# A change to a kernel

A Trainium2 kernel in Tile for eight cores. Each change is traced through the code before it is run; then its result is given, and at the end why.

## The inputs

From the reference program:

~~~python
D_MODEL = 1024
BATCH = 1
SEQ = 512
DEPTH = 2
CHUNK = 64
Q_BLOCK = 128
HEAD_DIM = 64
ROPE_THETA = 10000.0
NORM_EPS = 1e-6
SB_HEADS = 8
SB_WIDTH = SB_HEADS * HEAD_DIM
SW_HEADS = 8
SW_KV_HEADS = 2
SW_WINDOW = 128
SW_WINDOW_CHUNKS = SW_WINDOW // CHUNK
SW_WIDTH = SW_HEADS * HEAD_DIM
SW_KV_WIDTH = SW_KV_HEADS * HEAD_DIM
DF_HEADS = 4
DF_WIDTH = DF_HEADS * 2 * HEAD_DIM
N_BRANCH = 3
IN_SPLIT_WIDTHS = (SB_WIDTH, SB_WIDTH, SB_WIDTH, SB_WIDTH,
                   SW_WIDTH, SW_KV_WIDTH, SW_KV_WIDTH, SW_WIDTH,
                   DF_WIDTH, DF_WIDTH, DF_WIDTH, DF_WIDTH,
                   N_BRANCH * D_MODEL)
IN_WIDTH = sum(IN_SPLIT_WIDTHS)
kernel_name = "hybrid_stickbreak_swa_sink_diffattn_adaln"
_drawn_inputs = setup_float32
def setup_float32(seed: int = 0) -> dict:
    key = jax.random.key(0)
    ks = jax.random.split(key, 20)
    def nrm(k, shape, std):
        return jax.random.normal(k, shape, jnp.float32) * std
    return {
        "x": nrm(ks[0], (BATCH, SEQ, D_MODEL), 1.0),
        "c": nrm(ks[1], (BATCH, D_MODEL), 1.0),
        "norm_gain": 1.0 + nrm(ks[2], (DEPTH, D_MODEL), 0.01),
        "w_ada": nrm(ks[3], (DEPTH, D_MODEL, 3 * D_MODEL), 0.5 * D_MODEL ** -0.5),
        "b_ada": nrm(ks[4], (DEPTH, 3 * D_MODEL), 0.02),
        "w_in": nrm(ks[5], (DEPTH, D_MODEL, IN_WIDTH), D_MODEL ** -0.5),
        "sinks": nrm(ks[6], (DEPTH, SW_HEADS), 0.5),
        "lambda_q1": nrm(ks[7], (DEPTH, HEAD_DIM), 0.1),
        "lambda_k1": nrm(ks[8], (DEPTH, HEAD_DIM), 0.1),
        "lambda_q2": nrm(ks[9], (DEPTH, HEAD_DIM), 0.1),
        "lambda_k2": nrm(ks[10], (DEPTH, HEAD_DIM), 0.1),
        "df_subln_gain": 1.0 + nrm(ks[11], (DEPTH, 2 * HEAD_DIM), 0.01),
        "w_sb_out": nrm(ks[12], (DEPTH, SB_WIDTH, D_MODEL), SB_WIDTH ** -0.5),
        "w_sw_out": nrm(ks[13], (DEPTH, SW_WIDTH, D_MODEL), SW_WIDTH ** -0.5),
        "w_df_out": nrm(ks[14], (DEPTH, DF_WIDTH, D_MODEL), DF_WIDTH ** -0.5),
        "w_out": nrm(ks[15], (DEPTH, D_MODEL, D_MODEL), D_MODEL ** -0.5),
        "final_gain": 1.0 + nrm(ks[16], (D_MODEL,), 0.01),
    }
def setup_float32(seed=0):
    import zlib
    import numpy as np
    out = dict(_drawn_inputs(seed))
    spreads = {}
    factors = {'norm_gain': 8.0,
     'b_ada': 3.63,
     'sinks': 8.0,
     'lambda_q1': 8.0,
     'lambda_k1': 8.0,
     'lambda_q2': 8.0,
     'lambda_k2': 8.0,
     'df_subln_gain': 8.0,
     'final_gain': 5.725}
    for name, (base, spread) in spreads.items():
        noise = np.random.default_rng([zlib.crc32(name.encode()), seed]).standard_normal(out[name].shape)
        drawn = base * np.exp(spread * noise) if base else spread * noise
        out[name] = __import__('jax').numpy.asarray(drawn.astype(out[name].dtype))
    for name, factor in factors.items():
        out[name] = (out[name] * factor).astype(out[name].dtype)
    return out
def setup_inputs():
    return {k: jnp.asarray(v).astype(jnp.bfloat16) for k, v in setup_float32(0).items()}
~~~

## The kernel

This version passes the check below. Parts that the changes do not touch are left out, as marked.

~~~python
import math
import numpy as np
import ml_dtypes
from concourse import mybir, bass
AF = mybir.ActivationFunctionType
ALU = mybir.AluOpType
AX = mybir.AxisListType
BF = mybir.dt.bfloat16
F32 = mybir.dt.float32
FH = mybir.dt.float16
NEG = -1.0e30
EPS = 1e-6
SYNC = mybir.DependencyInfo(mybir.DependencyClass.Sync, mybir.DependencyReason.DATA)
def input_shard_spec():
    a = ("core_a", "core_b", "hbm")
    return {"w_ada": (None, None, a), "b_ada": (None, a)}
def _tables():
# ... lines 18 to 22 left out
    rope = np.concatenate([cos, sin], axis=1)
    ident = np.eye(128, dtype=np.float32)
# ... lines 25 to 32 left out
    ntri = -(k[:, None] > k[None, :]).astype(np.float32)
    nones = -np.ones((128, 128), np.float32)
    sbm = np.where(k[:, None] >= k[None, :], NEG, 0.0).astype(np.float32)
    mq = np.zeros((128, 128), np.float32)
    for g in range(2):
        mq[g * 64 + 0, 0:64] = 1.0
        mq[g * 64 + 1, 64:128] = 1.0
    consts = np.concatenate([ident, prot, ntri, nones, sbm, mq, -ident], axis=1)
    mk = np.zeros((2, 128, 768), np.float32)
    for par in range(2):
        A = par
        B = 3 - par
        for g in range(2):
            for c in range(2):
                r = g * 64 + c
                mk[par, r, 128 * A + 64 * (c + 1):256] = NEG
                mk[par, r, 256 + 128 * B + 64 * (c + 1):] = NEG
    mk = np.concatenate([mk[0], mk[1]], axis=1)
    bf = ml_dtypes.bfloat16
    pair = np.zeros((128, 128), np.float32)
    for i in range(128):
        pair[i, i % 64] = 1.0
        pair[i, 64 + i % 64] = 1.0
    f32c = np.concatenate([pair, prot, ident], axis=1).astype(np.float32)
    return rope.astype(np.float32), ident.astype(np.float16), consts.astype(bf), mk.astype(bf), f32c
def kernel(tc, ins, outs):
    nc = tc.nc
    V, S, G, T, SP = nc.vector, nc.scalar, nc.gpsimd, nc.tensor, nc.sync
    out = outs[0]
    pid = nc.partition_id()
    par = pid % 2
    head = pid // 2
    kvh = pid // 4
    rope_np, idh_np, consts_np, mk_np, f32_np = _tables()
    rope_d = nc.inline_tensor(rope_np, name="rope_c")
    consts_d = nc.inline_tensor(consts_np, name="consts_c")
    mk_d = nc.inline_tensor(mk_np, name="mk_c")
    f32_d = nc.inline_tensor(f32_np, name="f32_c")
    idh_d = nc.inline_tensor(idh_np, name="idh_c")
    x_in = ins["x"]
    w_in = ins["w_in"]
    import contextlib
    with contextlib.ExitStack() as es:
        P1 = es.enter_context(tc.sbuf_pool(name="p1", bufs=1))
        WK = es.enter_context(tc.sbuf_pool(name="wk", bufs=1))
        PS = es.enter_context(tc.psum_pool(name="ps", bufs=1))
        def t1(name, shape, dt=FH):
            return P1.tile(shape, dt, name=name, tag=name)
        def wk(name, shape, dt=FH, bufs=1, tag=None):
            return WK.tile(shape, dt, name=name, tag=tag or name, bufs=bufs)
        def bank(kind, bufs, dt=F32, cols=512):
            return PS.tile([128, cols], dt, name=kind, tag=kind, bufs=bufs)
        def pj(dt=F32, cols=512):
            return bank("pj", 3, dt, cols)
        def sb():
            return bank("sb", 3)
        def sc(dt=F32, cols=512):
            return bank("sc", 2, dt, cols)
        recent = []
        def load(dst, src, after=None, depth=None):
            d = SP.dma_start(out=dst, in_=src)
            if after is not None:
                tc.add_manual_dep(d.ins, after.ins.name, SYNC, reason="load order")
            if depth is not None and len(recent) >= depth:
# ... lines 97 to 103 stand in the diff
        proth = cons[:, 128:256]
        ntri = cons[:, 256:384]
        nones = cons[:, 384:512]
        sbm = cons[:, 512:640]
# ... lines 108 to 115 stand in the diff
        WM = [t1(f"wm_{l}", [128, 8, 3, 128], BF) for l in range(2)]
        WSS = [t1(f"wss_{l}", [128, 8, 128], BF) for l in range(2)]
        WDF = [t1(f"wdf_{l}", [128, 4, 128], BF) for l in range(2)]
        WO = [P1.tile([128, 8, 1024], BF, name=f"wo_{l}", tag="wo") for l in range(2)]
        xall = WO[0][:, 0:4, :]
        f32c = t1("f32c", [128, 384], F32)
        pair = f32c[:, 0:128]
        prot = f32c[:, 128:256]
        idf = f32c[:, 256:384]
        rope = t1("rope", [128, 2, 512], F32)
        mk = t1("mk", [128, 768], BF)
        lamv = t1("lamv", [128, 4, 2, 64], BF)
        snk = t1("snk", [128, 2, 8], BF)
        dgn = t1("dgn", [128, 2], BF)
        xown_b = t1("xown_b", [128, 512], BF)
        fg = t1("fg", [128, 512], BF)
        modr = [t1(f"modr{l}", [128, 8, 3], F32) for l in range(2)]
        hnr = t1("hnr", [128, 8, 8, 64])
        hnl = t1("hnl", [128, 8, 8, 64])
        yr = t1("yr", [128, 8, 512])
        dr = t1("dr", [128, 8, 256])
        mr = t1("mr", [128, 8, 64])
# ... lines 138 to 144 stand in the diff
            inc = cc.remote_dma_broadcast_einops(dst, src, remote_sem=s, repeat="R p f -> S p R f")
            cc.wait_inc(s, inc, acquire=[dst])
        def a2a(dst, src):
            s = next(sems)
            inc = cc.remote_dma_broadcast_einops(dst, src, remote_sem=s, rearrange="R p S f -> S p R f")
            cc.wait_inc(s, inc, acquire=[dst])
        def load_ada(l, **kw):
            load(wada[l][:], ins["w_ada"][l].rearrange("(k p) f -> p k f", p=128), **kw)
        def win(l, dst, off, base, n, **kw):
            load(dst, w_in[l].rearrange("(k p) f -> p k f", p=128)[:, :, bass.ds(off + base, n)], **kw)
        def load_qk(l, **kw):
            win(l, W3[l][:, :, 0, 0, :], pid * 64, 0, 64, **kw)
            kw.pop("after", None)
            win(l, W3[l][:, :, 0, 1, :], pid * 64, 512, 64, **kw)
            win(l, WD[l][:, :, 1, :], head * 128, 3840, 128, **kw)
            win(l, WD[l][:, :, 0, :], head * 128, 3328, 128, **kw)
        def load_rest(l, **kw):
            win(l, W3[l][:, :, 1, 0, :], pid * 64, 2048, 64, **kw)
            win(l, W3[l][:, :, 1, 1, :], kvh * 64, 2560, 64, **kw)
            win(l, WV[l][:, :, 0:64], pid * 64, 1024, 64, **kw)
            win(l, WV[l][:, :, 64:128], kvh * 64, 2688, 64, **kw)
            win(l, WV[l][:, :, 128:256], head * 128, 4352, 128, **kw)
            win(l, W3[l][:, :, 2, 0, :], pid * 64, 1536, 64, **kw)
            win(l, W3[l][:, :, 2, 1, :], pid * 64, 2816, 64, **kw)
            win(l, WD[l][:, :, 2, :], head * 128, 4864, 128, **kw)
            for b in (2, 0, 1):
                win(l, WM[l][:, :, b, :], pid * 128, 5376 + b * 1024, 128, **kw)
        def load_branch(l, **kw):
            cols = bass.ds(pid * 128, 128)
            load(WDF[l][:], ins["w_df_out"][l].rearrange("(r p) f -> p r f", p=128)[:, :, cols], **kw)
            load(WSS[l][0:64], ins["w_sb_out"][l].rearrange("(r p) f -> p r f", p=64)[:, :, cols], **kw)
            load(WSS[l][64:128], ins["w_sw_out"][l].rearrange("(r p) f -> p r f", p=64)[:, :, cols], **kw)
        def load_wo(l, **kw):
# ... lines 178 to 191 stand in the diff
        G.memset(qks[0:64], 0.125)
        G.memset(qks[64:128], 1.0)
        vsh = t1("vsh", [128, 4, 64])
        G.memset(vsh[0:64, 0, :], 0.0)
        wz = t1("wz", [128, 512], BF)
        G.memset(wz[:], 0.0)
        def warm(n):
            ps = pj()
            for _ in range(n):
# ... lines 201 to 211 stand in the diff
        def modulation(l):
            ps = pj()
            for j in range(3):
                for k in range(8):
                    T.matmul(ps[:, 2 * j:2 * j + 2], lhsT=wada[l][:, k, 128 * j:128 * j + 128], rhs=cs[:, k, :],
                             start=(k == 0), stop=(k == 7))
            ms = t1(f"ms{l}", [128, 3], F32)
            pv = ps[:, 0:6].rearrange("p (j a) -> p j a", a=2)
            V.tensor_tensor(out=ms[:], in0=pv[:, :, 0], in1=bada[:, l, :], op=ALU.add)
            last = V.tensor_tensor(out=ms[:], in0=pv[:, :, 1], in1=ms[:], op=ALU.add)
            bcast(modr[l][:], ms[:])
            return last
        def scale_cols(l):
            V.scalar_tensor_tensor(out=scol[l][:], in0=mts[l][:, 8:16], scalar=1.0, in1=ng[:, l, :], op0=ALU.add, op1=ALU.mult)
        def gate_rows(l):
            gcb = wk("gcb", [128, 8, 64])
            V.tensor_scalar(gcb[:], mts[l][:, 16:24].unsqueeze(2).to_broadcast([128, 8, 64]), 0.25, None, op0=ALU.mult)
            ps = pj()
            for j in range(4):
                for h in range(2):
# ... lines 232 to 245 stand in the diff
            dgf = wk("dgf", [128, 128], F32)
            V.tensor_scalar(dgf[:], ident, rs4[:, b:b + 1], None, op0=ALU.mult)
            V.tensor_copy(dg[:, b, 0], dgf[:])
            V.tensor_tensor(out=dg[:, b, 1], in0=dgf[:], in1=dg[:, b, 0], op=ALU.subtract)
        xT = [bank(k, n) for k, n in (("sb", 3), ("sb", 3), ("sb", 3), ("sc", 2), ("sc", 2), ("pj", 3), ("pj", 3), ("pj", 3))]
        for t in range(8):
            for b in range(4):
                for i in range(2):
                    T.matmul(xT[t][:, 128 * b:128 * b + 128], lhsT=xall[:, b, 128 * t:128 * t + 128], rhs=dg[:, b, i],
                             start=(i == 0), stop=(i == 1))
        load_qk(0, after=mod_done)
        load(f32c[:], f32_d[:, :])
        load(rope[:], rope_d[:, :].rearrange("p (a s) -> p a s", a=2))
        load(idh[:], idh_d[:, :])
        load(mk[:], mk_d[:, bass.ds(par * 768, 768)])
        load_rest(0)
        load(snk[:].rearrange("p l h -> p (l h)"),
             ins["sinks"].rearrange("(o l) h -> o (l h)", o=1).to_broadcast([128, 16]))
        for i, n in enumerate(("lambda_q1", "lambda_k1", "lambda_q2", "lambda_k2")):
            load(lamv[:, i].rearrange("p l d -> p (l d)"), ins[n].rearrange("(o l) d -> o (l d)", o=1).to_broadcast([128, 128]))
        load(dgn[:], ins["df_subln_gain"].rearrange("l p -> p l"))
        load_ada(1)
        load_branch(0, depth=3)
        for h in range(2):
            load(xown_b[64 * h:64 * h + 64, :], x_in[0, bass.ds(pid * 64, 64), 512 * h:512 * h + 512], depth=3)
            load(fg[64 * h:64 * h + 64, :],
                 ins["final_gain"][512 * h:512 * h + 512].rearrange("(o f) -> o f", o=1).to_broadcast([64, 512]), depth=3)
        load_wo(0, depth=3)
# ... lines 274 to 290 stand in the diff
        lprod = t1("lprod", [128, 2, 2, 64], F32)
        lsum = t1("lsum", [128, 4], F32)
        nlam = t1("nlam", [128, 2], F32)
        gn = t1("gn", [128, 2], F32)
        sk = t1("sk", [128, 2, 1], F32)
        xs = t1("xs", [128, 512], F32)
        linit = [0.8 - 0.6 * math.exp(-0.3 * l) for l in range(2)]
        def small_scalars():
            V.tensor_tensor(out=lprod[:, 0], in0=lamv[:, 0], in1=lamv[:, 1], op=ALU.mult)
            V.tensor_tensor(out=lprod[:, 1], in0=lamv[:, 2], in1=lamv[:, 3], op=ALU.mult)
            V.tensor_reduce(out=lsum[:], in_=lprod[:].rearrange("p a l d -> p (a l) d"), axis=AX.X, op=ALU.add)
            S.activation(out=lsum[:], in_=lsum[:], func=AF.Exp)
            for l in range(2):
                V.scalar_tensor_tensor(out=nlam[:, l:l + 1], in0=lsum[:, 2 + l:3 + l], scalar=-linit[l], in1=lsum[:, l:l + 1],
                                       op0=ALU.add, op1=ALU.subtract)
                V.tensor_scalar(gn[:, l:l + 1], dgn[:, l:l + 1], 1.0 - linit[l], None, op0=ALU.mult)
            V.tensor_copy(sk[:], snk[:, :, bass.ds(pid, 1)])
        def pair_rstd():
            junk = wk("junk", [128, 1024])
            ssq = wk("ssq", [128, 1], F32)
            S.activation(out=junk[:, 0:512], in_=xs[:], func=AF.Square, accum_out=ssq[:])
            ps = sc()
            T.matmul(ps[:, 0:1], lhsT=pair, rhs=ssq[:], start=True, stop=True)
            m = wk("msx", [128, 1], F32)
            V.tensor_scalar(m[:], ps[:, 0:1], 1.0 / 1024, EPS, op0=ALU.mult, op1=ALU.add)
            r = wk("rstd", [128, 1], F32)
            G.tensor_tensor(out=r[:], in0=m[:], in1=mhalf[:, 0:1], op=ALU.pow)
            return r
        def layer(l):
            w3, wvv, wd, wm = W3[l], WV[l], WD[l], WM[l]
# ... lines 321 to 330 stand in the diff
                            T.matmul(ps[:, 0:512], lhsT=lhs(t), rhs=h[:, :, t, :], start=(k == 0), stop=(k == last))
                        else:
# ... lines 333 to 342 stand in the diff
                G.tensor_tensor(out=tb[:, 0:n], in0=xf[:, 0:n], in1=cosv, op=ALU.mult)
# ... lines 344 to 369 stand in the diff
                S.activation(out=spt[i][:, 0:n], in_=zb[i][:, 0:n], func=AF.Softplus)
                S.activation(out=lst[i][:, 0:n], in_=zb[i][:, 0:n], func=AF.Softplus, scale=-1.0)
            spreg = [spt[0][:, 0:512], spt[1][:, 0:384], spt[2][:, 0:256], spt[1][:, 384:512]]
# ... lines 373 to 404 stand in the diff
                    for t in range(8):
                        for h in range(2):
# ... lines 407 to 426 stand in the diff
                lo = 64 * (c % 2)
                o = 128 * (c // 2)
                if c == 0:
                    T.matmul(ws[0:64, 64:128], lhsT=qw[:, 0:64], rhs=kw[:, 0:64], start=True, stop=True)
                else:
                    T.matmul(ws[lo:lo + 64, o:o + 128], lhsT=qw[:, 64 * c:64 * c + 64],
                             rhs=kw[:, 64 * c - 64:64 * c + 64], start=True, stop=True)
            nmx = wk("nmx", [128, 4], F32)
            V.tensor_reduce(out=nmx[:], in_=ws[:].rearrange("p (a b) -> p a b", a=4), axis=AX.X, op=ALU.max)
            V.tensor_scalar(nmx[:], nmx[:], sk[:, l, :], -1.0, op0=ALU.max, op1=ALU.mult)
            wp = wk("wp", [128, 4, 128])
            wsum = wk("wsum", [128, 4], F32)
            wsk = wk("wsk", [128, 4], F32)
            S.activation(out=wsk[:], in_=nmx[:], func=AF.Exp, bias=sk[:, l, :])
            for b in range(4):
                S.activation(out=wp[:, b], in_=ws[:, 128 * b:128 * b + 128], func=AF.Exp, bias=nmx[:, b:b + 1],
                             accum_out=wsum[:, b:b + 1])
            wr = wk("wr", [128, 4], F32)
            V.tensor_tensor(out=wsum[:], in0=wsum[:], in1=wsk[:], op=ALU.add)
# ... lines 446 to 456 stand in the diff
                for k in (2, 3, 4, 5, 0, 1):
                    T.transpose(dT[:, 128 * k:128 * k + 128], dp[:, c, 128 * k:128 * k + 128], idh[:])
                if c == 0:
                    V.tensor_copy(dpT[:, c], dT[:, 0:768])
                else:
                    S.activation(out=dpT[:, c], in_=dT[:, 0:768], func=AF.Copy)
            po = sc()
            pov = po[:].rearrange("p (x c e) -> p x c e", x=2, c=2)
            for c in range(2):
                for X in range(2):
                    for k in range(2 * X + 2):
                        T.matmul(pov[:, X, c], lhsT=dpT[:, c, 256 * X + 128 * k:256 * X + 128 * k + 128],
                                 rhs=vv[:, k, 128:256], start=(k == 0), stop=(k == 2 * X + 1))
            od0 = wk("od0", [128, 2, 128], F32)
            od = wk("od", [128, 2, 128], F32)
            S.activation(out=od0[:], in_=pov[:, :, 0], func=AF.Copy)
            dms = wk("dms", [128, 2], F32)
# ... lines 474 to 481 stand in the diff
            Gd = wk("Gd", [128, 256])
            ps = pj()
            proj(ps, lambda t: wd[:, t, 2, :], sel=True)
            th = wk("th", [128, 512], F32, bufs=2)
            S.activation(out=th[:, 0:256], in_=ps[:, 0:256], func=AF.Tanh, scale=0.5)
            V.tensor_scalar(th[:, 0:256], th[:, 0:256], 1.0, gn[:, l:l + 1], op0=ALU.add, op1=ALU.mult)
            V.tensor_tensor(out=Gd[:], in0=th[:, 0:256], in1=ps[:, 0:256], op=ALU.mult)
            Gz = wk("Gz", [128, 512])
            ps = pj()
            proj(ps, lambda t: w3[:, t, 2].rearrange("p a c -> p (a c)"))
# ... lines 492 to 497 stand in the diff
            pt = sc(FH, 512)
            for X in range(2):
                T.transpose(pt[:, 128 * X:128 * X + 128], dn[:, 128 * X:128 * X + 128], idh[:])
            dsnd = wk("dsnd", [128, 256])
            V.tensor_tensor(out=dsnd[:], in0=pt[:, 0:256], in1=Gd[:], op=ALU.mult)
            bcast(dr[:], dsnd[:])
            ysnd = wk("ysnd", [128, 512])
            py = sb()
            for a in range(4):
                T.matmul(py[0:64, 128 * a:512], lhsT=vv[:, a, 0:64], rhs=wreg[a], start=(a == 0), stop=(a == 3))
            V.tensor_tensor(out=ysnd[0:64], in0=py[0:64], in1=Gz[0:64], op=ALU.mult)
            bcast(yr[0:64], ysnd[0:64])
            py2 = sb()
            for c in range(8):
                b = c // 2
                vw = vv[:, b, 64:128] if c % 2 else vsh[:, b, :]
# ... lines 514 to 528 stand in the diff
                    src = dr[:, 2 * h + a, (128 if o == 384 else 0):][:, 0:n]
                    T.matmul(pdf[:, o:o + n], lhsT=WDF[l][:, h, :], rhs=src, start=(h == 0 and i == 0), stop=(h == 3),
                             skip_group_check=True)
            mb = [wk(f"mb{b}", [128, 512]) for b in range(3)]
            def gated(b, ps):
                V.scalar_tensor_tensor(out=mb[b][:], in0=gt[b][:], scalar=1.0, in1=ps[:], op0=ALU.add, op1=ALU.mult)
            gated(2, pdf)
            for r in range(8):
                T.matmul(psb[:], lhsT=WSS[l][0:64, r, :], rhs=yr[0:64, r, :], start=(r == 0), stop=(r == 7))
            gated(0, psb)
            V.tensor_tensor(out=mb[2][:], in0=mb[2][:], in1=mb[0][:], op=ALU.add)
            for r in range(8):
                T.matmul(psw[:], lhsT=WSS[l][64:128, r, :], rhs=yr[64:128, r, :], start=(r == 0), stop=(r == 7))
            gated(1, psw)
            msnd = wk("msnd", [128, 8, 64])
            V.tensor_tensor(out=msnd[:].rearrange("p s c -> p (s c)"), in0=mb[2][:], in1=mb[1][:], op=ALU.add)
            a2a(mr[:], msnd[:])
            if l == 0:
                scale_cols(1)
                gate_rows(1)
            po = pj()
            for k in range(2):
                for r in range(8):
                    for h2 in range(2):
                        T.matmul(po[64 * h2:64 * h2 + 64, 256 * k:256 * k + 256], lhsT=mr[:, r, :],
                                 rhs=WO[l][:, r, 512 * h2 + 256 * k:512 * h2 + 256 * k + 256], start=(r == 0), stop=(r == 7))
                cs_ = slice(256 * k, 256 * k + 256)
# ... lines 556 to 580 stand in the diff
        bcast(outr, of[:])
        for h in range(2):
            SP.dma_start(out=out[0].rearrange("(r q) f -> q r f", q=64)[:, :, 512 * h:512 * h + 512],
                         in_=outr[64 * h:64 * h + 64, :, :])
~~~

## The check

Each version is built for the chip and then run in the instruction-level simulator with its race detector on. The run must end, and the outputs must be finite and agree with the reference within bounds. A version can fail by a data race, a semaphore race, a deadlock, NaN or inf, wrong values, a read of memory that it has not written, or a refusal by the build. The simulator fills memory that was never written with NaN and refuses most reads of bytes that still belong to an earlier tile. Tile gives a tile its slot at its first write; tiles of one tag take their slots in the order in which the code first writes them, while other ready work may be reordered; a deadlock over slots is found when the kernel is built.

## Change 1, to the kernel above

~~~diff
--- before.py
+++ after.py
@@ -97,7 +97,7 @@
                 tc.add_manual_dep(d.ins, recent[-depth].ins.name, SYNC, reason="load depth")
             recent.append(d)
             return d
-        c_sb = t1("c_sb", [128, 8], BF)
+        rows = t1("rows", [128, 128], BF)
         cons = t1("cons", [128, 896], BF)
         idh = t1("idh", [128, 128])
         ident = cons[:, 0:128]
@@ -108,8 +108,6 @@
         mq = cons[:, 640:768]
         nident = cons[:, 768:896]
         wada = [t1(f"wada{l}", [128, 8, 384], BF) for l in range(2)]
-        bada = t1("bada", [128, 2, 3], BF)
-        ng = t1("ng", [128, 2, 8], BF)
         W3 = [t1(f"w3_{l}", [128, 8, 3, 2, 64], BF) for l in range(2)]
         WV = [t1(f"wv_{l}", [128, 8, 256], BF) for l in range(2)]
         WD = [t1(f"wd_{l}", [128, 8, 3, 128], BF) for l in range(2)]
@@ -138,7 +136,7 @@
         outr = hnr[:].rearrange("p r t c -> p r (t c)").bitcast(BF)
         recvs = modr + [hnr, yr, dr, mr]
         cc = es.enter_context(tc.collective(
-            replica_groups=[list(range(8))], shared_outs=[t[:] for t in recvs], sems=12))
+            replica_groups=[list(range(8))], shared_outs=[t[:] for t in recvs], sems=13))
         sems = iter(cc.sems)
         def bcast(dst, src):
             s = next(sems)
@@ -178,14 +176,16 @@
             for k in range(4):
                 load(WO[l][:, 2 * k:2 * k + 2],
                      ins["w_out"][l, 256 * k:256 * k + 256].rearrange("(r p) f -> p r f", p=128), **kw)
-        load(c_sb[:], ins["c"][0].rearrange("(k p) -> p k", p=128))
+        G.memset(rows[:], 0.0)
+        load(rows[0:8], ins["c"][0].rearrange("(k p) -> k p", p=128))
+        load(cons[:, 0:128], consts_d[:, 0:128])
         load_ada(0)
-        load(bada[:], ins["b_ada"].rearrange("l (j p) -> p l j", p=128))
+        load(rows[32:38], ins["b_ada"].rearrange("l (j p) -> (l j) p", p=128))
+        load(rows[64:80], ins["norm_gain"].rearrange("l (t p) -> (l t) p", p=128))
         xv = x_in[0].rearrange("(b p) f -> p b f", p=128)
-        load(xall[:, 0:2], xv[:, 0:2])
-        load(xall[:, 2:4], xv[:, 2:4])
-        load(cons[:], consts_d[:, :])
-        load(ng[:], ins["norm_gain"].rearrange("l (t p) -> p l t", p=128))
+        for b in range(4):
+            load(xall[:, b], xv[:, b])
+        load(cons[:, 128:896], consts_d[:, 128:896])
         mhalf = t1("mhalf", [128, 4], F32)
         G.memset(mhalf[:], -0.5)
         qks = t1("qks", [128, 1], F32)
@@ -201,11 +201,22 @@
                 T.matmul(ps[:], lhsT=wz[:, 0:128], rhs=wz[:], start=True, stop=True)
         ct = t1("ct", [128, 8], F32)
         cs = t1("cs", [128, 8, 2])
-        S.activation(out=ct[:], in_=c_sb[:], func=AF.Tanh, scale=0.5)
-        V.scalar_tensor_tensor(out=ct[:], in0=ct[:], scalar=1.0, in1=c_sb[:], op0=ALU.add, op1=ALU.mult)
+        cols = t1("cols", [128, 96], F32)
+        pc = pj(BF, 1024)
+        T.transpose(pc[:, 0:32], rows[0:32], ident[0:32, 0:32])
+        c_sb = cols[:, 0:8]
+        V.tensor_copy(c_sb, pc[:, 0:8])
+        S.activation(out=ct[:], in_=c_sb, func=AF.Tanh, scale=0.5)
+        V.scalar_tensor_tensor(out=ct[:], in0=ct[:], scalar=1.0, in1=c_sb, op0=ALU.add, op1=ALU.mult)
         V.tensor_scalar(ct[:], ct[:], 0.5, None, op0=ALU.mult)
         V.tensor_copy(cs[:, :, 0], ct[:])
         V.tensor_tensor(out=cs[:, :, 1], in0=ct[:], in1=cs[:, :, 0], op=ALU.subtract)
+        pc = pj(BF, 1024)
+        T.transpose(pc[:, 32:64], rows[32:64], ident[32:64, 32:64])
+        T.transpose(pc[:, 64:96], rows[64:96], ident[64:96, 64:96])
+        V.tensor_copy(cols[:, 32:96], pc[:, 32:96])
+        bada = cols[:, 32:38].rearrange("p (l j) -> p l j", l=2)
+        ng = cols[:, 64:80].rearrange("p (l t) -> p l t", l=2)
         scol = [t1(f"scol{l}", [128, 8], F32) for l in range(2)]
         gB = [t1(f"gB{l}", [128, 512], F32) for l in range(2)]
         mts = [modr[l][:].rearrange("p r j -> p (r j)") for l in range(2)]
@@ -232,14 +243,19 @@
                     T.matmul(ps[64 * h:64 * h + 64, 128 * j:128 * j + 128], lhsT=gcb[:, h * 4 + j, :], rhs=ident,
                              start=True, stop=True)
             S.activation(out=gB[l][:], in_=ps[:], func=AF.Copy)
-        warm(6)
+        warm(10)
         mod_done = modulation(0)
         ssq4 = t1("ssq4", [128, 4], F32)
         rs4 = t1("rs4", [128, 4], F32)
         dg = t1("dg", [128, 4, 2, 128])
         for b in range(4):
-            junk = wk("junk", [128, 1024])
-            S.activation(out=junk[:], in_=xall[:, b], func=AF.Square, accum_out=ssq4[:, b:b + 1])
+            if b % 2 == 0:
+                junk = wk("junk", [128, 1024])
+                S.activation(out=junk[:], in_=xall[:, b], func=AF.Square, accum_out=ssq4[:, b:b + 1])
+            else:
+                junk = wk("junkv", [128, 1024], tag="junk")
+                V.scalar_tensor_tensor(out=junk[:], in0=xall[:, b], scalar=1.0, in1=xall[:, b], op0=ALU.mult, op1=ALU.mult,
+                                       accum_out=ssq4[:, b:b + 1])
         V.tensor_scalar(ssq4[:], ssq4[:], 1.0 / 1024, EPS, op0=ALU.mult, op1=ALU.add)
         G.tensor_tensor(out=rs4[:], in0=ssq4[:], in1=mhalf[:], op=ALU.pow)
         for b in range(4):
@@ -274,17 +290,14 @@
         load_qk(1, depth=3)
         load_rest(1, depth=3)
         load_branch(1, depth=3)
-        load_wo(1, depth=3)
         scale_cols(0)
         for t in range(8):
-            hf = wk("hf", [128, 512], F32, bufs=2)
-            if t % 2:
-                S.activation(out=hf[:], in_=xT[t][:], func=AF.Identity, scale=scol[0][:, t:t + 1], bias=mts[0][:, t:t + 1])
-            else:
-                V.tensor_scalar(hf[:], xT[t][:], scol[0][:, t:t + 1], mts[0][:, t:t + 1], op0=ALU.mult, op1=ALU.add)
+            hf = wk("hf", [128, 512], F32, bufs=3)
             hv = hf[:].rearrange("p (r c) -> p r c", r=8)
-            S.activation(out=hnr[:, :, t, :], in_=hv, func=AF.Copy)
-            (V if t % 2 else G).tensor_tensor(out=hnl[:, :, t, :], in0=hv, in1=hnr[:, :, t, :], op=ALU.subtract)
+            xv3 = xT[t][:].rearrange("p (r c) -> p r c", r=8)
+            S.activation(out=hnr[:, :, t, :], in_=xv3, func=AF.Identity, scale=scol[0][:, t:t + 1], bias=mts[0][:, t:t + 1])
+            V.tensor_scalar(hf[:], xT[t][:], scol[0][:, t:t + 1], mts[0][:, t:t + 1], op0=ALU.mult, op1=ALU.add)
+            (V if t in (3, 6, 7) else G).tensor_tensor(out=hnl[:, :, t, :], in0=hv, in1=hnr[:, :, t, :], op=ALU.subtract)
         ropesel = t1("ropesel", [128, 2, 2, 128], F32)
         G.tensor_copy(ropesel[:, :, 0, :], rope[:, :, bass.ds(par * 128, 128)])
         G.tensor_copy(ropesel[:, :, 1, :], rope[:, :, bass.ds((3 - par) * 128, 128)])
@@ -321,10 +334,10 @@
             QD = F32 if l == 0 else FH
             rot = prot if l == 0 else proth
             blks = (par, 3 - par)
-            def proj(ps, lhs, sel=False, full=False):
-                srcs = (hnr, hnl) if full and l == 0 else (hnr,)
-                last = len(srcs) * 8 - 1
-                for i, h in enumerate(srcs):
+            two = l == 0
+            def proj(ps, lhs, sel=False, part=None):
+                last = 7 if part is None else 15
+                for i, h in (((0, hnr),) if part in (None, 0) else ((1, hnl),)):
                     for t in range(8):
                         k = 8 * i + t
                         if not sel:
@@ -333,10 +346,10 @@
                             for X, blk in enumerate(blks):
                                 T.matmul(ps[:, 128 * X:128 * X + 128], lhsT=lhs(t), rhs=h[:, bass.ds(blk * 2, 2), t, :],
                                          start=(k == 0 and X == 0), stop=(k == last), skip_group_check=True)
-            def rotary(ps, n, cosv, sinv, scale, outs_, name):
+            def rotary(ps, n, cosv, sinv, scale, outs_, alloc):
                 xf = wk(f"ropex{l}", [128, 512], QD, bufs=2)
                 S.activation(out=xf[:, 0:n], in_=ps[:, 0:n], func=AF.Identity, scale=scale)
-                rp = sc()
+                rp = alloc()
                 T.matmul(rp[:, 0:n], lhsT=rot, rhs=xf[:, 0:n], start=True, stop=True)
                 ta = wk("ropea", [128, 512], QD if l == 0 else FH, tag=f"ropea{l}")
                 tb = wk("ropeb", [128, 512], QD if l == 0 else FH, tag=f"ropeb{l}", bufs=2)
@@ -344,26 +357,35 @@
                 V.tensor_tensor(out=ta[:, 0:n], in0=rp[:, 0:n], in1=sinv, op=ALU.mult)
                 for dst, lo, hi in outs_:
                     V.tensor_tensor(out=dst, in0=ta[lo:hi, 0:n], in1=tb[lo:hi, 0:n], op=ALU.add)
+            fsb = lambda t: w3[:, t, 0].rearrange("p a c -> p (a c)")
+            fsw = lambda t: w3[:, t, 1].rearrange("p a c -> p (a c)")
+            fdk = lambda t: wd[:, t, 1, :]
+            fdq = lambda t: wd[:, t, 0, :]
+            psb_, psk = pj(), pj()
+            proj(psb_, fsb, part=0 if two else None)
+            proj(psk, fdk, part=0 if two else None)
+            psq = pj()
+            proj(psq, fdq, sel=True, part=0 if two else None)
+            if two:
+                proj(psb_, fsb, part=1)
+                proj(psk, fdk, part=1)
+                proj(psq, fdq, sel=True, part=1)
             qq = wk("qq", [64, 512])
             kk = wk("kk", [64, 512])
-            ps = pj()
-            proj(ps, lambda t: w3[:, t, 0].rearrange("p a c -> p (a c)"), full=True)
-            S.activation(out=qq[:], in_=ps[0:64], func=AF.Copy, scale=0.125)
-            V.tensor_copy(kk[:], ps[64:128])
+            S.activation(out=qq[:], in_=psb_[0:64], func=AF.Copy, scale=0.125)
+            kcopy = V.tensor_copy(kk[:], psb_[64:128])
+            zb = [sb() for _ in range(3)]
+            zreg = [zb[0][:, 0:512], zb[1][:, 0:384], zb[2][:, 0:256], zb[1][:, 384:512]]
+            for a in (0, 1, 3, 2):
+                T.matmul(zreg[a], lhsT=kk[0:64, 128 * a:128 * a + 128], rhs=qq[0:64, 128 * a:512], start=True, stop=False)
+                T.matmul(zreg[a][:, 0:128], lhsT=ident, rhs=sbm, start=False, stop=True)
+            if l == 1:
+                load_wo(1, depth=3, after=kcopy)
             dk = wk(f"dk{l}", [128, 512], QD)
             dq = wk(f"dq{l}", [128, 256], QD)
-            psk = pj()
-            proj(psk, lambda t: wd[:, t, 1, :], full=True)
-            rotary(psk, 512, rope[:, 0], rope[:, 1], 1.0, ((dk[:], 0, 128),), "dk")
-            psq = pj()
-            proj(psq, lambda t: wd[:, t, 0, :], sel=True, full=True)
+            rotary(psk, 512, rope[:, 0], rope[:, 1], 1.0, ((dk[:], 0, 128),), sc)
             rotary(psq, 256, ropesel[:, 0].rearrange("p a s -> p (a s)"), ropesel[:, 1].rearrange("p a s -> p (a s)"),
-                   0.125, ((dq[:], 0, 128),), "dq")
-            zb = [sb() for _ in range(3)]
-            zreg = [zb[0][:, 0:512], zb[1][:, 0:384], zb[2][:, 0:256], zb[1][:, 384:512]]
-            for a in range(4):
-                T.matmul(zreg[a], lhsT=kk[0:64, 128 * a:128 * a + 128], rhs=qq[0:64, 128 * a:512], start=True, stop=False)
-                T.matmul(zreg[a][:, 0:128], lhsT=ident, rhs=sbm, start=False, stop=True)
+                   0.125, ((dq[:], 0, 128),), sc)
             spt = [wk(f"spt{i}", [128, 512], BF) for i in range(3)]
             lst = [wk(f"lst{i}", [128, 512], BF) for i in range(3)]
             for i, n in enumerate((512, 512, 256)):
@@ -373,32 +395,31 @@
             qw = wk(f"qw{l}", [64, 512], QD)
             kw = wk(f"kw{l}", [64, 512], QD)
             ps = pj()
-            proj(ps, lambda t: w3[:, t, 1].rearrange("p a c -> p (a c)"), full=True)
-            rotary(ps, 512, rope[:, 0], rope[:, 1], qks[:], ((qw[:], 0, 64), (kw[:], 64, 128)), "w")
+            proj(ps, fsw, part=0 if two else None)
+            if two:
+                proj(ps, fsw, part=1)
             dmx = wk("dmx", [128, 2, 2], F32)
             dsum = wk("dsum", [128, 2, 2], F32)
             dp = wk("dp", [128, 2, 768])
-            for X in (1, 0):
+            def df_scores(X, alloc):
                 n = 256 * (X + 1)
+                pss = [alloc(), alloc()]
                 for c in range(2):
-                    ps = sc()
                     lo = 64 * c
-                    T.matmul(ps[:, 0:n], lhsT=dq[lo:lo + 64, 128 * X:128 * X + 128], rhs=dk[lo:lo + 64, 0:n],
+                    T.matmul(pss[c][:, 0:n], lhsT=dq[lo:lo + 64, 128 * X:128 * X + 128], rhs=dk[lo:lo + 64, 0:n],
                              start=True, stop=False)
-                    T.matmul(ps[:, 0:n], lhsT=mq[lo:lo + 64], rhs=mk[lo:lo + 64, 256 * X:256 * X + n],
+                for c in range(2):
+                    lo = 64 * c
+                    T.matmul(pss[c][:, 0:n], lhsT=mq[lo:lo + 64], rhs=mk[lo:lo + 64, 256 * X:256 * X + n],
                              start=False, stop=True)
-                    V.tensor_reduce(out=dmx[:, X, c:c + 1], in_=ps[:, 0:n], axis=AX.X, op=ALU.max, negate=True)
-                    S.activation(out=dp[:, c, 256 * X:256 * X + n], in_=ps[:, 0:n], func=AF.Exp,
+                for c in range(2):
+                    V.tensor_reduce(out=dmx[:, X, c:c + 1], in_=pss[c][:, 0:n], axis=AX.X, op=ALU.max, negate=True)
+                    S.activation(out=dp[:, c, 256 * X:256 * X + n], in_=pss[c][:, 0:n], func=AF.Exp,
                                  bias=dmx[:, X, c:c + 1], accum_out=dsum[:, X, c:c + 1])
-            if l == 0:
-                small_scalars()
-            drt = wk("drt", [128, 2], F32)
-            V.reciprocal(drt[:], dsum[:, :, 1])
-            V.scalar_tensor_tensor(out=drt[:], in0=drt[:], scalar=nlam[:, l:l + 1], in1=dsum[:, :, 0], op0=ALU.mult, op1=ALU.mult)
-            deps = wk("deps", [128, 2], F32)
-            V.scalar_tensor_tensor(out=deps[:], in0=dsum[:, :, 0], scalar=EPS, in1=dsum[:, :, 0], op0=ALU.mult, op1=ALU.mult)
+            df_scores(1, sc)
+            rotary(ps, 512, rope[:, 0], rope[:, 1], qks[:], ((qw[:], 0, 64), (kw[:], 64, 128)), pj)
             vv = wk("vv", [128, 4, 256])
-            for i in range(2):
+            def values(i):
                 ps = pj()
                 for b in range(2):
                     blk = 2 * i + b
@@ -407,20 +428,15 @@
                             T.matmul(ps[64 * h:64 * h + 64, 256 * b:256 * b + 256], lhsT=hnr[:, 2 * blk + h, t, :],
                                      rhs=wvv[:, t, :], start=(t == 0), stop=(t == 7))
                 S.activation(out=vv[:, 2 * i:2 * i + 2].rearrange("p b c -> p (b c)"), in_=ps[:], func=AF.Copy)
-            G.tensor_copy(vsh[0:64, 1:4, :], vv[64:128, 0:3, 64:128])
-            G.tensor_copy(vsh[64:128, 0:4, :], vv[0:64, 0:4, 64:128])
-            for i, n in enumerate((512, 512, 256)):
-                T.matmul(zb[i][:, 0:n], lhsT=nident, rhs=lst[i][:, 0:n], start=True, stop=False, skip_group_check=True)
-            for a in range(4):
-                for b in range(a, 4):
-                    o = 128 * (b - a)
-                    n = 512 - 128 * b
-                    T.matmul(zreg[a][:, o:o + n], lhsT=(ntri if a == b else nones), rhs=spreg[b][:, 0:n],
-                             start=False, stop=(b == 3), skip_group_check=True)
-            wT = [wk(f"wT{i}", [128, 512], tag=f"lst{i}") for i in range(3)]
-            for i, n in enumerate((512, 512, 256)):
-                S.activation(out=wT[i][:, 0:n], in_=zb[i][:, 0:n], func=AF.Exp)
-            wreg = [wT[0][:, 0:512], wT[1][:, 0:384], wT[2][:, 0:256], wT[1][:, 384:512]]
+            values(0)
+            df_scores(0, pj)
+            if l == 0:
+                small_scalars()
+            drt = wk("drt", [128, 2], F32)
+            V.reciprocal(drt[:], dsum[:, :, 1])
+            V.scalar_tensor_tensor(out=drt[:], in0=drt[:], scalar=nlam[:, l:l + 1], in1=dsum[:, :, 0], op0=ALU.mult, op1=ALU.mult)
+            deps = wk("deps", [128, 2], F32)
+            V.scalar_tensor_tensor(out=deps[:], in0=dsum[:, :, 0], scalar=EPS, in1=dsum[:, :, 0], op0=ALU.mult, op1=ALU.mult)
             ws = pj()
             V.memset(ws[0:64, 0:64], NEG)
             for c in range(8):
@@ -446,11 +462,21 @@
             V.reciprocal(wr[:], wsum[:])
             for b in range(4):
                 V.tensor_scalar(wp[:, b], wp[:, b], wr[:, b:b + 1], None, op0=ALU.mult)
-            wpT = wk("wpT", [128, 512])
-            pT = pj(FH, 512)
-            for b in range(4):
-                T.transpose(pT[:, 128 * b:128 * b + 128], wp[:, b], idh[:])
-            V.tensor_copy(wpT[:], pT[:])
+            values(1)
+            V.tensor_copy(vsh[0:64, 1:4, :], vv[64:128, 0:3, 64:128])
+            V.tensor_copy(vsh[64:128, 0:4, :], vv[0:64, 0:4, 64:128])
+            for i, n in enumerate((512, 512, 256)):
+                T.matmul(zb[i][:, 0:n], lhsT=nident, rhs=lst[i][:, 0:n], start=True, stop=False, skip_group_check=True)
+            for a in range(4):
+                for b in range(a, 4):
+                    o = 128 * (b - a)
+                    n = 512 - 128 * b
+                    T.matmul(zreg[a][:, o:o + n], lhsT=(ntri if a == b else nones), rhs=spreg[b][:, 0:n],
+                             start=False, stop=(b == 3), skip_group_check=True)
+            wT = [wk(f"wT{i}", [128, 512], tag=f"lst{i}") for i in range(3)]
+            for i, n in enumerate((512, 512, 256)):
+                S.activation(out=wT[i][:, 0:n], in_=zb[i][:, 0:n], func=AF.Exp)
+            wreg = [wT[0][:, 0:512], wT[1][:, 0:384], wT[2][:, 0:256], wT[1][:, 384:512]]
             dpT = wk("dpT", [128, 2, 768])
             for c in range(2):
                 dT = sc(FH, 1024)
@@ -474,8 +500,9 @@
             for X in range(2):
                 V.scalar_tensor_tensor(out=od[:, X], in0=pov[:, X, 1], scalar=drt[:, X:X + 1], in1=od0[:, X],
                                        op0=ALU.mult, op1=ALU.add)
-                junk = wk("junk", [128, 1024])
-                S.activation(out=junk[:, 0:128], in_=od[:, X], func=AF.Square, accum_out=dms[:, X:X + 1])
+                junk = wk("junkd", [128, 128])
+                V.scalar_tensor_tensor(out=junk[:], in0=od[:, X], scalar=1.0, in1=od[:, X], op0=ALU.mult, op1=ALU.mult,
+                                       accum_out=dms[:, X:X + 1])
             V.scalar_tensor_tensor(out=dms[:], in0=dms[:], scalar=1.0 / 128, in1=deps[:], op0=ALU.mult, op1=ALU.add)
             drs = wk("drs", [128, 2], F32)
             G.tensor_tensor(out=drs[:], in0=dms[:], in1=mhalf[:, 0:2], op=ALU.pow)
@@ -492,6 +519,11 @@
             th = wk("th", [128, 512], F32, bufs=2)
             S.activation(out=th[:], in_=ps[:], func=AF.Tanh, scale=0.5)
             V.scalar_tensor_tensor(out=Gz[:], in0=th[:], scalar=1.0, in1=ps[:], op0=ALU.add, op1=ALU.mult)
+            wpT = wk("wpT", [128, 512])
+            pT = pj(FH, 512)
+            for b in range(4):
+                T.transpose(pT[:, 128 * b:128 * b + 128], wp[:, b], idh[:])
+            V.tensor_copy(wpT[:], pT[:])
             dn = wk("dn", [128, 256])
             for X in range(2):
                 V.tensor_scalar(dn[:, 128 * X:128 * X + 128], od[:, X], drs[:, X:X + 1], None, op0=ALU.mult)
@@ -514,15 +546,15 @@
                 T.matmul(py2[64:128, 64 * c:64 * c + 64], lhsT=vw, rhs=wpT[:, 64 * c:64 * c + 64], start=True, stop=True)
             V.tensor_tensor(out=ysnd[64:128], in0=py2[64:128], in1=Gz[64:128], op=ALU.mult)
             bcast(yr[64:128], ysnd[64:128])
+            if l == 0:
+                modulation(1)
+                gate_rows(0)
+                V.tensor_copy(xs[:], xown_b[:])
             gt = [wk(f"gt{b}", [128, 512]) for b in range(3)]
             for b in (2, 0, 1):
                 ps = pj()
                 proj(ps, lambda t: wm[:, t, b, :])
                 S.activation(out=gt[b][:], in_=ps[:], func=AF.Tanh, scale=0.5)
-            if l == 0:
-                modulation(1)
-                gate_rows(0)
-                V.tensor_copy(xs[:], xown_b[:])
             psb, psw, pdf = sb(), sb(), sb()
             for h in range(4):
                 for i, (a, o, n) in enumerate(((0, 0, 128), (1, 128, 256), (0, 384, 128))):
@@ -556,25 +588,31 @@
                 xg = wk("xg", [128, 256], F32, bufs=2)
                 V.tensor_tensor(out=xg[:], in0=po[:, cs_], in1=gB[l][:, cs_], op=ALU.mult)
                 V.tensor_tensor(out=xs[:, cs_], in0=xs[:, cs_], in1=xg[:], op=ALU.add)
-        layer(0)
+        with tc.manual_schedule(engines={mybir.EngineType.PE}):
+            layer(0)
         r = pair_rstd()
         xn = wk("xn", [128, 512], F32)
         V.tensor_scalar(xn[:], xs[:], r[:], None, op0=ALU.mult)
-        hT = t1("hT", [128, 512])
-        pt = sc()
+        hT = [t1(f"hT{h}", [128, 256]) for h in range(2)]
+        pt = [sc(), sc()]
+        for h in range(2):
+            for j in range(4):
+                T.transpose(pt[h][:, 64 * j:64 * j + 64], xn[64 * h:64 * h + 64, 128 * j:128 * j + 128],
+                            idf[64 * h:64 * h + 64, 64 * h:64 * h + 64])
+        scb = scol[1][:].unsqueeze(2).to_broadcast([128, 8, 64])
+        shb = mts[1][:, 0:8].unsqueeze(2).to_broadcast([128, 8, 64])
+        hx = wk("hx", [128, 256], F32, tag="xg", bufs=2)
+        V.tensor_tensor(out=hx[:].rearrange("p (t c) -> p t c", t=4), in0=pt[0][:, 0:256].rearrange("p (t c) -> p t c", t=4),
+                        in1=scb[:, 0:4], op=ALU.mult)
+        V.tensor_tensor(out=hT[0][:].rearrange("p (t c) -> p t c", t=4), in0=hx[:].rearrange("p (t c) -> p t c", t=4),
+                        in1=shb[:, 0:4], op=ALU.add)
         for j in range(4):
-            T.transpose(pt[:, 128 * j:128 * j + 128], xn[:, 128 * j:128 * j + 128], idf)
-        for j in range(4):
-            for h in range(2):
-                t = h * 4 + j
-                src = pt[:, 128 * j + 64 * h:128 * j + 64 * h + 64]
-                dst = hT[:, 64 * t:64 * t + 64]
-                if h == 0:
-                    V.tensor_scalar(dst, src, scol[1][:, t:t + 1], mts[1][:, t:t + 1], op0=ALU.mult, op1=ALU.add)
-                else:
-                    S.activation(out=dst, in_=src, func=AF.Identity, scale=scol[1][:, t:t + 1], bias=mts[1][:, t:t + 1])
-        bcast(hnr[:].rearrange("p r t c -> p r (t c)"), hT[:])
-        layer(1)
+            S.activation(out=hT[1][:, 64 * j:64 * j + 64], in_=pt[1][:, 64 * j:64 * j + 64], func=AF.Identity,
+                         scale=scol[1][:, 4 + j:5 + j], bias=mts[1][:, 4 + j:5 + j])
+        for h in range(2):
+            bcast(hnr[:, :, 4 * h:4 * h + 4, :].rearrange("p r t c -> p r (t c)"), hT[h][:])
+        with tc.manual_schedule(engines={mybir.EngineType.PE}):
+            layer(1)
         r = pair_rstd()
         of = t1("of", [128, 512], BF)
         V.scalar_tensor_tensor(out=of[:], in0=xs[:], scalar=r[:], in1=fg[:], op0=ALU.mult, op1=ALU.mult)
~~~

### Trace

1. Hunks in order.
- `c_sb`, `bada`, `ng` go; `rows` [128,128] bf16 comes in.
- `sems` goes from 12 to 13.
- Loads: `rows` gets a memset and three row DMAs (partitions 0:8, 32:38, 64:80). `cons` is split at column 128, and `xall` is loaded in four parts.
- Small vectors become columns by `T.transpose` into two `pc` tiles (tag `pj`), copied to `cols` [128,96] F32.
- `warm(10)`; the squares alternate between ScalarE and VectorE on tag `junk`.
- Entry norm: `hnr` comes straight from `xT`, and `hf` has 3 buffers. `load_wo(1)` moves into layer 1 behind `kcopy`.
- `proj` takes `part`; `rotary` takes `alloc`. Projections, scores, values and window attention are reordered over `pj`/`sc`/`sb`.
- `junkd` and the `wpT` block move; `modulation(1)` and `gate_rows(0)` move before the gates.
- PE is in manual order inside both layers. `pt` becomes two `sc` tiles, `hT` two tiles, and the `hnr` broadcast two halves.

2. Semaphores. Does 13 cover the calls? Modulation uses 2. Each layer uses `dr`, two `yr` halves and one `a2a`, so 8 in all. The `hnr` halves use 2 and `outr` uses 1. The sum is 13, so `next(sems)` never runs out.

3. Rows. Who writes `rows[0:32]` before the first transpose? `G.memset(rows[:], 0.0)` fills everything and the DMA replaces 0:8, so rows 8..31 are zero. Rows 38..63 and 80..95 are zero likewise. `ident[0:32, 0:32]` lies in the `cons[:, 0:128]` load. No unwritten byte is read there. The column maps hold: `b_ada` row l*3+j goes to `cols[:, 32:38]` with l=2 outer, and `norm_gain` row l*8+t goes to `cols[:, 64:80]`.

4. Transposes, first `pc`. The input is [32,128] and the output [128,32] bf16, in the input dtype, at unit step and even count. `pj(BF, 1024)` is 2048 bytes, one bank. It is a single write from row tile 0, then `V.tensor_copy(c_sb, pc[:, 0:8])`. Clean.

5. Transposes, second `pc`:
`T.transpose(pc[:, 32:64], rows[32:64], ident[32:64, 32:64])`
`T.transpose(pc[:, 64:96], rows[64:96], ident[64:96, 64:96])`
Both have a contraction of 32 partitions. The first starts at partition 32, so its row tile is 32. The second starts at 64, so its row tile is 64. Both write all 128 partitions of the same 2 KiB bank: bytes 64..127 and bytes 128..191.
Question: does anything hold the second back until the first has written? The columns are disjoint, so there is no data dependency. Between two TensorE instructions on one tile, Tile relies on queue order only. The Trainium skill's PSUM page states that different row tiles may not access one PSUM bank at the same time, that software must synchronise them, and that two such writes into one bank × quadrant raise a collision. Its TensorE page says that matmuls in different row groups run concurrently, starting about 4 ns apart, with weight loads pulled ahead. In-order start and end therefore does not separate the writes. The readers' waits come later, at `V.tensor_copy(cols[:, 32:96], pc[:, 32:96])`.
Could other PE work always separate them? Nothing is written between them in the code, and both become ready once the two small DMAs land. This stays open as an unordered bank access.

6. Is the same pattern found elsewhere in this version? In `df_scores`, c=0 uses rows 0:64 and c=1 rows 64:128, but `pss[0]` and `pss[1]` are different tiles. In the layer boundary, h=0 uses rows 0:64 and h=1 rows 64:128, with `pt = [sc(), sc()]`, again one bank each. `psb` and `psw` are separate too. The zreg pair mixes a 64-row tile with the full 128-row `ident`; those overlap in rows, so they are not disjoint row tiles. Only the second `pc` puts two row tiles in one bank.

7. PSUM slots under manual PE order. Up to `pT`, `pj` goes per layer psb_, psk, psq, fsw, rp, values0, two df0, ws, values1, Gd, Gz, pT. Trip 4 (fsw) needs psb_ free: its readers are the `qq` and `kk` copies. Trip 5 (rp) needs psk, read by the dk rotary. Trip 6 needs psq, read by the dq rotary. Trip 10 (values1) needs df0's first tile, read by reduce and Exp. Every release stands earlier in the code than its taker. `sc` goes rp, rp, two df1, two dT, po, pt; `sb` holds `zb` until the Exp, then py. No cycle shows.

8. Accumulation. `part=0` starts at k=0 and `part=1` stops at k=15, each projection in its own bank, so interleaving psb_, psk and psq does not clear another's bits. In `zb[1]`, zreg[1] is finished by its `sbm` matmul before zreg[3] starts; the clear touches bits, not data. Values hold.

9. Remote `hnr` halves. Can a peer still be reading `hnr` from layer 0? `hT` needs `mr` from all peers, and each peer's `msnd` follows all three `gt` projections and its `vv`, Gd and Gz users. Moving `modulation(1)` forward does not alter that chain. The slice `4 * h:4 * h + 4` merges (t c) contiguously into 256 elements.

10. `pt[h]` column 64j holds feature chunk 4h+j; `scb[:, 0:4]` and `scol[1][:, 4 + j:5 + j]` match. Each VectorE instruction there takes one PSUM input. `load_wo(1, ..., after=kcopy)` writes WO[1] after layer 0 has read WO[0]; `kcopy` does not depend on WO[1], so no loop forms. `junkv` on tag `junk` merely serialises.

11. Weighing. The values, counts and slots come out consistent. The one place without an ordering line is the second `pc` bank, written by row tiles 32 and 64 back to back, early in the kernel on every core. The forecast is a data race in the form of a PSUM bank conflict. The remaining doubt is whether the checker sees two short transposes as overlapping.

Verdict before the run: it fails with a data race (chance of passing: 22 in 100).

### Result

The version was refused by the build.

~~~text
ValueError: Not enough space for pool "wk" with 74.15625 kb per partition, max_allocated=0 in MemoryType.SB. There was 73.03125 kb per partition left
Pool allocated at kernel.py:77
~~~

## Trying a fix

The message says that pool "wk" asks for 74.15625 kb per partition where 73.03125 kb are left, so it is 1.125 kb, or 1152 bytes, too large. A tag takes `bufs` slots of its largest tile. The change raises `hf` [128,512] F32 from `bufs=2` to `bufs=3`, one more slot of 2048 bytes, and adds `junkd` with 256 bytes; `rows` and `cols` in "p1" take 640 more bytes, less the three small tiles removed. The extra `hf` slot sets it off: without it the pool would fit. A repair must free at least 1152 bytes. `xn` is also [128,512] F32 and is first written after layer 0, when the last `hf` has long been read, yet has its own 2048 bytes. Placing it on tag `hf` keeps all three buffers and `junkd`.

~~~diff
--- before.py
+++ after.py
@@ -592,5 +592,5 @@
             layer(0)
         r = pair_rstd()
-        xn = wk("xn", [128, 512], F32)
+        xn = wk("xn", [128, 512], F32, tag="hf", bufs=3)
         V.tensor_scalar(xn[:], xs[:], r[:], None, op0=ALU.mult)
         hT = [t1(f"hT{h}", [128, 256]) for h in range(2)]
~~~

Removing the separate `xn` slot frees 2048 bytes: "wk" falls to 72.15625 kb and leaves 0.875 kb. The shared slot adds only a wait on `hf` readers that finish before layer 0's projections, so no cycle forms. The check can then meet what this refusal hid: the two row tiles of step 5 in one `pc` bank, or a slot deadlock under manual PE order. The first is a real hazard on the chip, and whether the detector reports it is the main doubt. Chance of passing: 62 in 100.

The patched version failed with a data race.

~~~text
concourse.bass_interp.WorkerRaceCondition: Worker process crashed during simulation: 1 (exit code 1), 2 (exit code 1), 3 (exit code 1), 4 (exit code 1), 5 (exit code 1), 6 (exit code 1), 7 (exit code 1)
Worker 1 raised bass_rust.PsumBankConflict: PSUM bank conflict (core 0): PE WRITE(pj_178) and the earlier PE WRITE(pj_178) both use PSUM bank 2, partitions 0-31, and nothing orders them: the earlier instruction is PE instruction #4 and engine PE is only synchronized with PE instructions through #0. PSUM collision: two Tensor Engine matmuls from different row tiles (stationary operands at SBUF partitions 32 and 64, tiling mode 32x128) write the same PSUM bank quadrant (partitions 0-127 and 0-127) without ordering. The PE array runs different row tiles of one tiling mode concurrently; on trn2 th [cut]
[cut]
~~~

### A second try, on top of the first

The first fault is gone: "wk" fits, the version builds, and the bank conflict that the refusal hid now shows. Trace step 5 had found it. The printed part of the message, which is cut, names `pj_178`, bank 2, with stationary operands at partitions 32 and 64: the two transposes of `rows[32:64]` and `rows[64:96]` into the second `pc`. The later one knows PE instructions only through #0, while the earlier write is #4, and Tile adds nothing beyond queue order between them. A repair must leave no two row tiles writing that bank unordered. One transpose of all of `rows` through the full `ident` uses one row tile of 128 partitions, needs no further bank, and puts the same values in `pc[:, 32:96]`. The other printed pairs, in `df_scores`, `pt`, and `psb` with `psw`, already use separate banks.

~~~diff
--- before.py
+++ after.py
@@ -213,6 +213,5 @@
         V.tensor_tensor(out=cs[:, :, 1], in0=ct[:], in1=cs[:, :, 0], op=ALU.subtract)
         pc = pj(BF, 1024)
-        T.transpose(pc[:, 32:64], rows[32:64], ident[32:64, 32:64])
-        T.transpose(pc[:, 64:96], rows[64:96], ident[64:96, 64:96])
+        T.transpose(pc[:, 0:128], rows[:], ident)
         V.tensor_copy(cols[:, 32:96], pc[:, 32:96])
         bada = cols[:, 32:38].rearrange("p (l j) -> p l j", l=2)
~~~

One instruction writes the bank, and the copy into `cols` waits for it, so the reported pair no longer exists. The memset covers every partition of `rows`, so the wider read meets no unwritten byte, and `pc` has 1024 columns for the 128 written. The slot and space totals stay the same. The run stopped near its start, so both layers, the manual PE order and the split `hnr` broadcast are still untested; they carry the remaining risk. Chance of passing: 73 in 100.

The patched version passed the check.

The pass confirms the two patches together: the pool fits, and a single transpose leaves no second row tile in that bank. It shows nothing of a chip, since the patched version was not run on one. The patches cure both faults; `xn` gives up its own slot, the two transposes become one, and the rest of the change stays. The first forecast said that `hf` readers "finish before layer 0's projections". By data, the subtractions into `hnl` must precede only the `part=1` projections; the `part=0` ones read `hnr` alone.

## Why change 1 failed

Two rules decide the case. All tags of both SBUF pools share one room per partition: change 1 added 2304 bytes to `wk` and took a net 544 from what `p1` leaves. The kernel before it had 1696 bytes spare, and that margin protected it.

Two TensorE writes from different row tiles of one tiling mode into one PSUM bank and quadrant need an order beyond the queue's, even when their columns are disjoint. The kernel before the change made no such pair here: it loaded `c_sb`, `bada` and `ng` as columns by DMA, with no transposes.

The trace in hindsight. No step formed the SBUF space sum. Step 1 noted that "`hf` has 3 buffers" and step 10 looked at tag `junk` only for order, but neither set `bufs=3`, `junkd`, `rows` and `cols` against the room left. Step 1 also wrote that "`junkd` and the `wpT` block move", which is false for `junkd`: it is a new tag, where the code before used tag `junk`. Step 10 wrote that "Each VectorE instruction there takes one PSUM input", which is false for the write of `hT[0]`: it reads `hx` and `shb`, both in SBUF. That slip does no harm, since the limit is at most one PSUM input. Step 11 then held that "values, counts and slots come out consistent", although only PSUM slots had been counted. It was assumed that the added bytes would fit. The Trainium skill's SBUF page gives roughly 208 KiB per partition as usable, and a sum over both pools against that figure would have shown how little was left.

The forecast of a data race was right about a fault that the refusal by the build hid. Once the pool fitted, the run reported the pair of step 5, which also settled the doubt that step 11 left open: the detector does report two short transposes that nothing orders. Steps 5 and 6 hold. The pass of the patched version bears out that this was the one such pair that the check objects to.

To carry over. When a change raises `bufs` or adds tags and tiles in a kernel whose SBUF is nearly full, add up every tag of both pools in bytes (slots times the largest tile, small tiles rounded up) before weighing races.
